# Four-layer network of retention, mLSTM and chunked RWKV sequence mixing

A Trainium2 kernel in Tile, and a series of changes to it. Each change is traced through the code, then its result is given.

`run` applies `retention`, `mlstm`, `rwkv` and `retention` again to the activation `self.X`, and streams the weights in through `self.nc.sync.dma_start`. In `rk_core` the RWKV layer runs as a software pipeline: `ORDER` interleaves the stages `P`, `G`, `H`, `I`, `J`, `T` and `A` over eight values of `n`, each with four units of 64 tokens (two chunks, two directions) for four head pairs. PE forms the products in PSUM tiles such as `g2`, `ps` and `pp`, ScalarE and VectorE move them to SBUF rings, and `step` carries the state `S` from chunk to chunk. `gram` places its 64-row tiles with `o = 64 * (h ^ p // 2)`, so inside one PSUM bank each half of the partitions is written by one row tile, and `step` loads `V` with the same swap of halves. Tile derives all semaphores from the reads and writes of the tiles.

## The inputs

The reference program's inputs, by name, type and shape:

~~~text
x: float32 [1, 256, 1024]
c: float32 [1, 1024]
ctx: float32 [1, 256, 1024]
c_ctx: float32 [1024]
ada_w: float32 [4, 1024, 3072]
ada_b: float32 [4, 3072]
ln_g: float32 [4, 1024]
ln_b: float32 [4, 1024]
ret_w_in: float32 [2, 1024, 6144]
ret_decay: float32 [2, 2, 4]
ret_w_out: float32 [2, 2048, 1024]
ml_w_in: float32 [1, 1024, 4096]
ml_conv_w: float32 [1, 3, 2048]
ml_conv_b: float32 [1, 2048]
ml_w_qkv: float32 [1, 3, 512, 4, 4]
ml_gate_w: float32 [1, 2, 6144, 8]
ml_gate_b: float32 [1, 2, 8]
ml_skip: float32 [1, 2048]
ml_gn_g: float32 [1, 2048]
ml_w_out: float32 [1, 2048, 1024]
rk_mix: float32 [1, 6, 1024]
rk_w_rkvg: float32 [1, 4, 1024, 1024]
rk_w0: float32 [1, 2, 1024]
rk_w1: float32 [1, 2, 1024, 64]
rk_w2: float32 [1, 2, 64, 1024]
rk_a0: float32 [1, 2, 1024]
rk_a1: float32 [1, 2, 1024, 64]
rk_a2: float32 [1, 2, 64, 1024]
rk_k_k: float32 [1, 1024]
rk_k_a: float32 [1, 1024]
rk_r_k: float32 [1, 16, 64]
rk_gn_g: float32 [1, 1024]
rk_gn_b: float32 [1, 1024]
rk_w_out: float32 [1, 1024, 1024]
~~~

## The kernel

This version passes the check below. Parts that the changes do not touch are left out, as marked.

~~~python
from contextlib import ExitStack
import numpy as np
import concourse.bass as bass
import concourse.tile as tile
from concourse import mybir
F32 = mybir.dt.float32
F32R = mybir.dt.float32r
PSUM = bass.MemoryType.PSUM
DRAM = bass.MemoryType.DRAM
ACT = mybir.ActivationFunctionType
OP = mybir.AluOpType
D = 1024
KT = D // 128
T = 512
HALF = 256
ALPHA = (2.0 * 4) ** 0.25
LN_EPS = 1e-5
HEAD_EPS = 1e-6
GN_EPS = 64e-5
CTX, LAT = 0, 1
QSLOTS = dict(q=6, lnsq=2, lnt=2)
FILL = (1, 1, 0, 1, 1, 1, 0)
MSEQ = "Z0 Z2 F0 S0 X Z4 Z3 Z1 Z5 Z7 V0 R0 Z6 A F1 A W0 S1 V1 O0 F2 R1 W1 O1 A S2 V2 A R2 A F3 W2 S3 V3 R3 A W3 O2"
STN, FPM = 12, 2
LNV = (0, 1, 4)
S1, S2, GSTEP = 1, 2, 4
CS, AKN, GN, WN, RBN, KBN = 8, 8, 4, 4, 5, 2
ENG = (0, 0, 1, 1, 1, 0, 0, 0)
EARLY, FIN = 0, 3
TPW = 2, 4, 4
UPS = ()
ORDER = "P0 P1 G0 G1 G2 G3 H0 H1 H2 H3 I0 J0 A0 T0-1 T1-1 T2-1 T3-1"
CS2 = {"th": 2}
RET_SLOTS = dict(v=(8, "vh vl qh sg"), z=(5, "zl"), colb=(1, "colb"), m=(3, "mself mtmp"), p=(1, "p32"), s=(29, ""), lnpart=(1, "lnpart"))
ADA3 = 0, 0, 0, 0, 0, 0, 1, 6
REST = 12, 3, 0, 0
ML_SLOTS = dict(x=(8, "xc"), sd=(7, "sd sq gq gc"), s=(5, ""), w=(5, "xmr W rd dm"), wqk=(2, "wqkh lss ngm"), v=(9, "vh vl xcs szt xm gwt"), wv=(1, "wv"))
M1_SLOTS = dict(z=(12, "zh zl ng"), m=(4, "szr wqkl"), xm=(3, "acc cv Wl colb lnpart rxm"))
def f(ap):
    return ap.bitcast(F32)
class Norm:
# ... lines 42 to 56 left out
    def add(self, c):
        net, nc, x = self.net, self.net.nc, self.x[c]
        if c == 0:
            ps = net.pt("ps", HALF)
            nc.tensor.matmul(ps, net.ones, x, start=True, stop=True)
            self.m0 = net.q("lnm0")
            nc.scalar.activation(self.m0, ps, ACT.Copy, scale=1.0 / 128)
            self.sums = net.pt("ps")
        nc.vector.tensor_tensor(out=x, in0=x, in1=self.m0, op=OP.subtract)
        q = net.q("lnsq")
        nc.scalar.activation(q, x, ACT.Square)
        j = c % 4
        for n, src in enumerate((x, q)):
            nc.tensor.matmul(self.sums[32 * j:32 * j + 32, n * HALF:n * HALF + HALF], net.ones[:, 0:32], src,
                             start=c < 4 and n == 0, stop=c >= 4 and n == 1, tile_position=(0, 32 * j))
    def stats(self):
        net, nc, i, st = self.net, self.net.nc, self.i, self.st
        col = net.pq.tile([128, 6], F32, tag="lncol", bufs=2, name="lncol")
        dm, v, rs = col[:, 0:2], col[:, 4:6], col[:, 2:4]
        part, pc = net.t("lnpart"), net.pt("ps", 4)
        nc.scalar.activation(part, self.sums, ACT.Copy, scale=1.0 / 32)
        for n in range(4):
            nc.tensor.matmul(pc[:, n:n + 1], part[:, n * 128:n * 128 + 128], net.ones[:, 0:1], start=True, stop=True)
        nc.scalar.activation(col[:, 0:4], pc, ACT.Copy, scale=1.0 / D)
        nc.vector.tensor_tensor(out=v, in0=dm, in1=dm, op=OP.mult)
# ... lines 82 to 87 left out
    def finish(self):
        net, nc, i, st, x = self.net, self.net.nc, self.i, self.st, self.x
        sl = slice(st * HALF, st * HALF + HALF)
        for k in range(KT):
# ... lines 92 to 101 left out
            else:
                nc.scalar.activation(net.hH[k][:, sl], t, ACT.Identity, bias=b)
                nc.vector.scalar_tensor_tensor(out=net.hL[k][:, sl], in0=t, scalar=b, in1=f(net.hH[k][:, sl]), op0=OP.add, op1=OP.subtract)
        if i < net.nl - 1 and (st == LAT or i < 2):
            net.late.append(self)
    def late(self):
        nc = self.net.nc
        for k in range(KT):
            x = self.x[k]
            nc.gpsimd.tensor_tensor(out=x, in0=x, in1=self.rs, op=OP.mult)
            nc.gpsimd.tensor_scalar(out=x, in0=x, scalar1=self.cs[:, 2, k:k + 1], scalar2=self.cs[:, 3, k:k + 1], op0=OP.mult, op1=OP.add)
class Net:
    def __init__(self, es, tc, a, out, nlayers=4):
# ... lines 115 to 125 left out
        c = lambda name, *shape: self.const.tile([128, *shape], F32, name=name)
# ... lines 127 to 142 left out
        self.X = [self.px.tile([128, T], F32, tag=f"x{k}", name=f"x{k}") for k in range(KT)]
# ... lines 144 to 146 left out
    def rsqrt(self, out, x):
        self.nc.gpsimd.tensor_tensor(out=out, in0=x, in1=self.nhalf[:, 0:x.shape[-1]], op=OP.pow)
    def pool(self, es, name, bufs, **kw):
        return es.enter_context(self.tc.tile_pool(name=name, bufs=bufs, **kw))
    def filler(self, n=0):
        if self.fill and FILL[n]:
            self.ada(*self.fill.pop(0))
    def run_late(self):
        for ln in self.late:
            ln.late()
        self.late = []
    def open_pw(self, name, bufs=(3, 4, 4), side="right"):
        self.pw_bufs = bufs
        self.pw_es = ExitStack()
        self.pw = self.pool(self.pw_es, "pw" + name, 3, side=side)
    def open_po(self, name):
        self.po_es = ExitStack()
        self.po = self.pool(self.po_es, "po" + name, 4, space=PSUM)
    def open_slots(self, es, name, groups, side="left"):
        pool = self.pool(es, name, 1, side=side)
        self.groups.update({n: (pool, tag, bufs) for tag, (bufs, names) in groups.items() for n in names.split() + [""] * (tag == "s")})
    def t(self, name, dt=F32, n=512):
        pool, tag, bufs = self.groups.get(name) or self.groups[""]
        t = pool.tile([128, 512], dt, tag=tag, bufs=bufs, name=name)
        return t if n == 512 else t[:, 0:n]
    def q(self, name, n=HALF):
        tag = name if name in QSLOTS else "q"
        t = self.pq.tile([128, HALF], F32, tag=tag, bufs=QSLOTS[tag], name=name)
        return t if n == HALF else t[:, 0:n]
    def new_h(self, i=0):
        if i == 2:
            self.h32 = self.ph.tile([128, KT, 512], F32, tag="A", name="h32")
            return
        self.hA = self.ph.tile([128, KT, 512], F32R, tag="A", name="hA")
        self.hB = self.ph.tile([128, KT, 512], F32R, tag="B", name="hB")
        self.hH = [self.hA[:, k] for k in range(KT)]
        self.hL = [self.hB[:, k] for k in range(KT)]
    def pt(self, tag, n=512):
        pool = self.po if tag == "po" else self.psum
        t = pool.tile([128, 512], F32, tag=tag, name=tag)
        return t if n == 512 else t[:, 0:n]
    def raw(self, src, n):
        t = self.pw.tile([128, 1024], F32, tag="wraw", bufs=self.pw_bufs[0], name="wraw")
        self.nc.sync.dma_start(t.rearrange("p (k n) -> p k n", n=n), src)
        return t
    def split(self, t, n):
        nc = self.nc
        h = self.pw.tile([128, 1024], F32R, tag="wh", bufs=self.pw_bufs[1], name="wh")
        l = self.pw.tile([128, 1024], F32R, tag="wl", bufs=self.pw_bufs[2], name="wl")
        nc.scalar.activation(h, t, ACT.Copy)
        self.nsplit += 1
        (nc.gpsimd if self.nsplit % 4 in self.psplit else nc.vector).tensor_tensor(out=l, in0=t, in1=f(h), op=OP.subtract)
        r = lambda x: x.rearrange("p (k n) -> p k n", n=n)
        return r(h), r(l)
    def unit(self, w, n0, n=256, lo=0, hi=None):
        src = w[:, n0:n0 + n].rearrange("(k p) n -> p k n", p=128)
        out = []
        g = 1024 // n
        for k0 in range(lo, hi or src.shape[1], g):
            h, l = self.split(self.raw(src[:, k0:k0 + g], n), n)
            out += [(h[:, k], l[:, k]) for k in range(g)]
        return out
    def mm3(self, ps, lhs, rhs, start=True, stop=True):
        mm = self.nc.tensor.matmul
        mm(ps, lhs[0], rhs[0], start=start, stop=False)
        mm(ps, lhs[0], rhs[1], start=False, stop=False)
        mm(ps, lhs[1], rhs[0], start=False, stop=stop)
    def proj(self, w, c, lo, hi):
        ps = self.pt("pp", hi - lo)
        s = slice(c * 128, c * 128 + 128)
        for k in range(KT):
            self.mm3(ps, (w[k][0][:, s], w[k][1][:, s]), (self.hH[k][:, lo:hi], self.hL[k][:, lo:hi]), k == 0, k == KT - 1)
        return ps
    def first_proj(self, jobs, by_k=False, po=4):
        out = [self.pt("po" if n < po else "pp", T - lo) for n, (_, _, lo) in enumerate(jobs)]
        if by_k:
# ... lines 223 to 234 left out
        return out
    def halves(self, src, h, l, eng=None):
        self.nc.scalar.activation(h, src, ACT.Copy)
        (eng or self.nc.vector).tensor_tensor(out=l, in0=src, in1=f(h), op=OP.subtract)
        return h, l
    def ada(self, i, pieces, nb=4, slots=None):
        nc = self.nc
        if i not in self.mods:
            self.mods[i] = self.const.tile([128, 24, 2], F32, name=f"mod{i}")
# ... lines 244 to 261 left out
    def shift(self, i, k, st):
        return self.mods[i][:, k, st:st + 1]
    def scale1(self, i, k, st):
        return self.mods[i][:, 8 + k, st:st + 1]
    def gate(self, i, k, st):
        return self.mods[i][:, 16 + k, st:st + 1]
    def make_h(self, i, k, st, src, s, b):
        nc = self.nc
        sl = slice(st * HALF, st * HALF + HALF)
        out = self.h32[:, k, sl] if i == 2 else self.q("hfull")
        nc.vector.tensor_scalar(out=out, in0=src, scalar1=s, scalar2=b, op0=OP.mult, op1=OP.add)
        if i != 2:
            h, l = self.hH[k][:, sl], self.hL[k][:, sl]
            nc.scalar.activation(h, out, ACT.Copy)
            (nc.gpsimd if k % 2 else nc.vector).tensor_tensor(out=l, in0=out, in1=f(h), op=OP.subtract)
    def start(self):
        nc = self.nc
        units = self.first = [[], []]
        with ExitStack() as es:
            ps = self.pool(es, "st", 1, side="right")
            def raw(src, n):
                t = ps.tile([128, 1024], F32, tag="raw", bufs=STN, name="raw")
                nc.sync.dma_start(t.rearrange("p (k n) -> p k n", n=n), src)
                return t
# ... lines 286 to 298 left out
    def add_out(self, i, c, st, ps):
        sl = slice(st * HALF, st * HALF + HALF)
        x = self.X[c][:, sl]
        self.nc.vector.scalar_tensor_tensor(out=x, in0=ps, scalar=self.gate(i, c, st), in1=x, op0=OP.mult, op1=OP.add)
    def out_rows(self, i, w, r0, z, lo0, streams, units=None):
        units = units or [self.unit(w[r0:r0 + 512], u * 256) for u in range(4)]
        last = r0 + 512 == w.shape[0]
# ... lines 306 to 330 left out
        if last:
            norms[0].stats()
            norms[0].finish()
    def log_sigmoid_(self, x, tl):
        nc = self.nc
        e, s, s2, p = tl("lse"), tl("lss"), tl("lsq"), tl("lsp")
# ... lines 337 to 355 left out
    def columns(self, ps, parts):
        for n, (t, x) in enumerate(parts):
            self.nc.tensor.matmul(ps[:, t:t + 1], x, self.ones[:, 0:1], start=n == 0, stop=n == len(parts) - 1)
    def rows(self, col, n, tag="ps"):
        b = self.t("colb", n=n)
        self.nc.vector.tensor_copy(b.rearrange("p (t m) -> p t m", m=128), col.unsqueeze(2).broadcast_to([128, n // 128, 128]))
        ps = self.pt(tag, n)
        for t in range(n // 128):
            self.nc.tensor.matmul(ps[:, t * 128:t * 128 + 128], b[:, t * 128:t * 128 + 128], self.ident, start=True, stop=True)
        return ps
    def rsqrt_rows(self, squares, n, scale, eps, tag="ps"):
        nc = self.nc
        m = n // 128
        col = self.pq.tile([128, 4], F32, tag="col", bufs=2, name="col")[:, 0:m]
        pc = self.pt(tag, m)
        self.columns(pc, [(t, x[:, t * 128:t * 128 + 128]) for x in squares for t in range(m)])
        nc.scalar.activation(col, pc, ACT.Identity, scale=scale, bias=eps)
        self.rsqrt(col, col)
        return self.rows(col, n, tag)
    def retention(self, i, j):
# ... lines 376 to 378 left out
        with ExitStack() as es:
            cst = self.pool(es, f"rc{i}", 1)
            c = lambda name, *shape: cst.tile([128, *shape], F32, name=name)
# ... lines 382 to 399 left out
            def first(h):
                qk, v = self.ret_qk(h, *args), []
                self.ret_v(h, v, 0, w_in)
                return qk, v
# ... lines 404 to 461 left out
    def ret_values(self, h, qk, v, w_in, w_out, streams, rope, w384, lg, lgx):
# ... lines 463 to 466 left out
        P = []
# ... lines 468 to 514 left out
    def mlstm(self, i, j):
        nc, a = self.nc, self.a
        w_in, w_out = a["ml_w_in"][j], a["ml_w_out"][j]
        with ExitStack() as es:
# ... lines 519 to 523 left out
            c = lambda name, *shape: cst.tile(list(shape), F32, name=name)
# ... lines 525 to 544 left out
            def gate_load(g):
                gwt[g] = [self.t("gwt") for _ in range(3)]
                for x in range(3):
                    nc.sync.dma_start(gwt[g][x].rearrange("p (k n) -> p k n", n=128), a["ml_wT"][x][:, 4 * g:4 * g + 4])
            xcd = self.dram.tile([8, 128, T], F32, name="xcd")
            xm, xc, gwt = [], [], {}
            xmd = self.dram.tile([16, 128, T], F32, name="xmd")
# ... lines 552 to 588 left out
            sz = [self.dram.tile([128, T], F32, name=f"sz{k}") for k in range(16)]
            xd = [self.dram.tile([128, T], F32, name=f"xe{k}") for k in range(KT)]
# ... lines 591 to 613 left out
            def S(h):
                st["s", h] = self.ml_scores(h, st["f", h], *cols[1:])
            def V(h):
                st["v", h] = self.ml_v(h, xmd)
            def R(h):
                st["r", h] = self.ml_rd(st["s", h][1])
            def W(h):
                st["z", h] = self.ml_values(h, st["s", h][0], st["r", h], st["v", h], gng, sz, xc, skip)
            def O(h):
                self.out_rows(i, w_out, 512 * h, st["z", h], 0, (CTX, LAT))
            def X(_):
                self.X = [self.px.tile([128, T], F32, tag=f"x{k}", name=f"x{k}") for k in range(KT)]
                for k in range(KT):
                    nc.sync.dma_start(self.X[k], xd[k])
            def A(_):
                self.filler()
# ... lines 630 to 633 left out
    def ml_gates(self, gps, sel, gb, cst):
# ... lines 635 to 646 left out
        B, G = r("B"), r("G")
        def scan(out, x, op, other):
            nc.vector.tensor_tensor_scan(out=out[0:32], data0=other[0:32], data1=x[0:32], initial=0.0, op0=op[0], op1=op[1])
            yield
            init = 0.0
            for s in (slice(0, HALF), slice(HALF, T)):
                rv = lambda t: t[32:64, s][:, ::-1]
                nc.vector.tensor_tensor_scan(out=rv(out), data0=rv(other), data1=rv(x), initial=init, op0=op[0], op1=op[1])
                init = out[32:64, s.start:s.start + 1]
            yield
# ... lines 657 to 662 left out
        dg = self.dram.tile([64, T], F32, name="dg")
        nc.sync.dma_start(dg, G)
        cols = []
        for t, nm in ((ig, "gcol"), (B, "ecol")):
            col = cst.tile([128, 4, 64], F32, name=nm)
# ... lines 668 to 673 left out
    def ml_front(self, h, xc, dg, masks):
# ... lines 675 to 686 left out
        if h:
            hA = self.ph.tile([128, KT, 512], F32R, tag="A", name="mA")
            hB = self.ph.tile([128, KT, 512], F32R, tag="B", name="mB")
            xt, ut = ([(t[:, c], t[:, 4 + c]) for c in range(4)] for t in (hA, hB))
        else:
            xt = [(self.t("zh", F32R), self.t("zl", F32R)) for c in range(4)]
            ut = [[self.px.tile([128, T], F32R, tag=f"x{2 * c + n}", name="mu") for n in range(2)] for c in range(4)]
# ... lines 694 to 714 left out
    def ml_scores(self, h, parts, gcol, ecol):
        nc = self.nc
        x, u, ng, ngm = parts
        SD = {}
# ... lines 719 to 757 left out
        den = self.pq.tile([128, 8], F32, tag="den", bufs=2, name="den")
# ... lines 759 to 764 left out
    def ml_rd(self, den):
        out = []
        for d in range(2):
            r = self.t("rd")
            self.nc.scalar.activation(r, self.rows(den[:, 4 * d:4 * d + 4], T), ACT.Copy)
            out.append(r)
        return out
    def ml_v(self, h, xmd):
# ... lines 773 to 776 left out
        for jt in range(4):
# ... lines 778 to 784 left out
            nm = self.pq.tile([128, 1], F32, tag="nm", bufs=4, name="nm")
# ... lines 786 to 791 left out
    def ml_values(self, h, SD, rd, v, gng, sz, xc, skip):
# ... lines 793 to 800 left out
        for jt in range(4):
# ... lines 802 to 804 left out
            W = self.t("W", n=n)
# ... lines 806 to 837 left out
    def spans(jt, d):
        if jt < 2:
            return [slice(jt * 128, T)] if d == 0 else [slice(0, T)] if jt else [slice(0, 128), slice(HALF, T)]
        return [slice(jt * 128, T)] if d == 0 else [slice(HALF, jt * 128 + 128)]
    def rwkv(self, i, j):
        nc, a = self.nc, self.a
        mm = nc.tensor.matmul
        with ExitStack() as es:
            prk = self.pool(es, "rk", 1)
            c = lambda name, *shape: prk.tile([128, *shape], F32, name=name)
            K = {}
# ... lines 849 to 854 left out
            def load(names):
                for nm, _ in names:
                    nc.sync.dma_start(K[nm], a["rk_" + nm])
            def load_rest():
                load(consts[4:])
                nc.vector.tensor_scalar(out=K["ka2"], in0=K["ka"], scalar1=-1.0, scalar2=2.0, op0=OP.mult, op1=OP.add)
                for nm in ("w0", "a0", "rk"):
                    nc.vector.tensor_scalar(out=K[nm], in0=K[nm], scalar1=0.5, scalar2=None, op0=OP.mult)
# ... lines 863 to 868 left out
            B = {nm: self.dram.tile([8, 128, T], F32, name="m" + nm) for nm in ("k", "kk", "r", "g", "z")}
            B["V"] = self.dram.tile([T, D], F32, name="mV")
            xd = [self.dram.tile([128, T], F32, name=f"xd{p}") for p in range(8)]
# ... lines 872 to 898 left out
    def rk_pair(self, tag):
        return [self.t(tag, F32R) for _ in range(2)]
    def rk_project(self, K, B, p1, p0, load_rest):
        nc, a = self.nc, self.a
        mm = nc.tensor.matmul
        cs = lambda name: p0.tile([128, 4, 128], F32, tag="cs", bufs=CS, name=name).rearrange("p q t -> p (q t)")
        h = self.h32
        xx = self.ph.tile([128, KT, 512], F32, tag="B", name="xx")
# ... lines 907 to 934 left out
        def mixed(m, k, sl=slice(0, T)):
            t = self.t("rxm")[:, sl]
            nc.vector.scalar_tensor_tensor(out=t, in0=xx[:, k, sl], scalar=K["mix"][:, m, k:k + 1], in1=h[:, k, sl], op0=OP.mult, op1=OP.add)
            return t
        def mix_split(m, sl=slice(0, T)):
            if sl.start == 0:
                hs = [self.rk_pair("szr") for _ in range(2)]
                for pool, tag, n in ((p0, "AD0", 1024), (p1, "W0", 1536), (p1, "W1", 1536)):
                    t = pool.tile([128, n], F32R, tag=tag, bufs=1, name="xk")
# ... lines 944 to 948 left out
        def lora(sl):
            for ps, (m, out, fn), w in zip(lps, loras, lw):
                for k in range(KT):
                    mm(ps[:, sl], w[:, k], mixed(m, k, sl), start=k == 0, stop=k == KT - 1)
                nc.scalar.activation(out[:, sl], ps[:, sl], fn)
        w = a["rk_w_rkvg"]
        loras = (1, K["tw"], ACT.Tanh), (4, K["ta"], ACT.Copy)
        lw = [p0.tile([128, KT, 128], F32, tag=tag, bufs=1, name="lw") for tag in ("LS", "O2")]
# ... lines 957 to 963 left out
        first = self.first_proj([(x, cc, 0) for x in wu for cc in range(2)])
        lps = [self.pt("ps") for _ in loras]
        lora(slice(0, T))
        for u in range(0, 4, 2):
            kk, nps = [], self.pt("ps")
            for p in range(2 * u, 2 * u + 4):
                if u and p % 2 == 0:
                    wk = self.unit(w[1], p * 128)
                ps = self.proj(wk, p % 2, 0, T) if u else first[p]
                t, t2 = cs("kt"), p1.tile([128, 768], F32, tag="AK", bufs=4, name="kkt")[:, 0:512]
# ... lines 974 to 979 left out
                j = 32 * (p % 4)
                mm(nps[j:j + 32], K["hs32"], s, start=True, stop=True, tile_position=(0, j))
            rn = cs("rn")
            nc.scalar.activation(rn, nps, ACT.Sqrt)
            nc.vector.tensor_scalar(out=rn, in0=rn, scalar1=1e-12, scalar2=None, op0=OP.max)
            nc.vector.reciprocal(rn, rn)
            for p in range(2 * u, 2 * u + 4):
                ps = self.pt("ps")
                j = 32 * (p % 4)
                mm(ps, K["hb32"][j:j + 32], rn[j:j + 32], start=True, stop=True, tile_position=(j, 0))
                t = kk[p % 4]
                nc.vector.tensor_tensor(out=t, in0=t, in1=ps, op=OP.mult)
                nc.sync.dma_start(B["kk"][p], t)
        return h, xx
    def rk_rest(self, K, B, xd, h, xx, few, pairs):
# ... lines 995 to 997 left out
        def mix(m):
            hs = []
            for k in range(KT):
                t = self.t("rxm")
                nc.vector.scalar_tensor_tensor(out=t, in0=xx[:, k], scalar=K["mix"][:, m, k:k + 1], in1=h[:, k], op0=OP.mult, op1=OP.add)
                hs.append(self.halves(t, *pairs[m](k)))
            return hs
        def keep(fn, ps, dst):
            for c in range(0, ps.shape[-1], 256):
                ev[0] += 1
                t = few[ev[0] % len(few)]
                nc.scalar.activation(t, ps[:, c:c + 256], fn)
                nc.sync.dma_start(dst[:, c:c + 256], t)
        def by_feature(hs, w, fn, dst):
            for u in range(4):
                wu = self.unit(w, u * 256)
                for cc in range(2):
                    ps = self.pt("pp")
                    s = slice(cc * 128, cc * 128 + 128)
                    for k in range(KT):
# ... lines 1018 to 1028 left out
        for u in range(4):
            wu = self.unit(w[2], u * 256)
            for tt in range(4):
                ps = self.pt("pp", 256)
                s = slice(tt * 128, tt * 128 + 128)
                for k in range(KT):
# ... lines 1035 to 1040 left out
    def rk_core(self, es, e0, K, B, xd, h, xx, p1, p0):
        nc = self.nc
        mm = nc.tensor.matmul
        pg = self.pool(es, "g2", 1, space=PSUM)
        pool = {}
        tl = lambda tag, n, *shape: pool.get(tag, p1).tile([128, *shape], F32, tag=tag, bufs=n, name=tag)
        def slot(name):
            p, tag, n = pool.get(name) or (p0, "cs", CS)
            return p.tile([128, 4, 128], F32, tag=tag, bufs=n, name=name)
        fin = lambda name: pool["fin"].tile([128, 4, 128], F32, tag="fin", bufs=FIN, name=name)
        bank = lambda tag: self.pt(tag).rearrange("p (q t) -> p q t", q=4)
        two = lambda: pg.tile([128, 4, 256], F32, tag="g2", bufs=2, name="g2")
        copy = lambda o, x: nc.scalar.activation(o, x, ACT.Copy)
        vcopy = lambda o, x: nc.vector.tensor_copy(o, x)
        cat = lambda t: t.rearrange("p h t -> p (h t)")
        class Ring:
            def __init__(self, tiles, init=lambda t: None):
                self.t, self.n, self.init = [], 0, init
                self.more(tiles)
            def more(self, tiles):
                self.t += tiles
                for t in tiles:
                    self.init(t)
            def next(self):
                self.n += 1
                return self.t[(self.n - 1) % len(self.t)]
        zero = lambda t: (nc.gpsimd if ENG[4] else nc.vector).memset(t, 0.0)
        own = lambda p, name, ms, *shape: [p.tile([128, *shape], F32, name=f"{name}{m}") for m in ms]
        few = [self.q(nm) for nm, n in QSLOTS.items() for _ in range(n)]
        f32r = lambda p, tag, n, cols: p.tile([128, cols], F32R, tag=tag, bufs=n, name=tag)
        def spare(k):
            if k < 2:
                return [f32r(p1, "AK", 4, 768)[:, 0:512] for _ in range(2)]
            if k < 5:
                t = f32r(p0, ("AD0", "LS", "O2")[k - 2], 1, 1024)
                return t[:, 0:512], t[:, 512:1024]
            if k < 7:
                return [self.px.tile([128, 512], F32R, tag=f"x{2 * k - 6 + n}", name="xv") for n in range(2)]
            return self.rk_pair("zh")
# ... lines 1080 to 1083 left out
        pa = self.ph.tile([128, 4, 2, 4, 2, 64], F32, tag="A", name="bdA")
        pb = self.ph.tile([128, 8, 4, 2, 64], F32, tag="B", name="bdB")
        rb, rk = Ring([pa[:, m] for m in (0, 1)], zero), Ring([pa[:, m] for m in (2, 3)][:KBN], zero)
        rV, rR = [Ring([pb[:, m] for m in ms], zero) for ms in ((0, 1), (2, 3))]
        M = pb[:, 4:8].rearrange("p u q h t -> p (u q) h t")
# ... lines 1089 to 1091 left out
        rW = Ring([p1.tile([128, 4, 2, 192], F32, tag=f"W{m}", bufs=1, name=f"W{m}") for m in range(2)], lambda t: nc.gpsimd.tensor_copy(
            t[:, :, :, 128:192], K["II"].unsqueeze(1).unsqueeze(1).broadcast_to([128, 4, 2, 64])))
        rRB = Ring([self.px.tile([128, 4, 128], F32, tag=f"x{m}", name=f"RB{m}") for m in range(4)])
        rL = Ring(own(p0, "eL", range(2), 4, 2, 65), lambda t: nc.vector.memset(t[:, :, :, 0:1], 1.0))
        block = lambda tag: p0.tile([128, 32, 32], F32, tag=tag, bufs=1, name=tag)
        rA = Ring([block("AD0")], zero)
        rAK = Ring([p1.tile([128, 4, 192], F32, tag="AK", bufs=4, name="AK") for _ in range(4)])
        S = {}
        Y, bon = {}, {}
        heads = [(h, slice(64 * h, 64 * h + 64)) for h in range(2)]
        hrk = p1.tile([128, 8, 32], F32, name="hrk")
        for p in range(8):
            nc.vector.tensor_scalar(out=hrk[:, p], in0=K["hs32"], scalar1=K["rk"][:, p:p + 1], scalar2=None, op0=OP.mult)
        c0 = -0.5 * float(np.exp(-0.5))
        E_L, E_B, E_K, E_Y, E_V = [nc.gpsimd if x else nc.vector for x in ENG[:3] + ENG[6:8]]
        qcopy = copy if ENG[5] & 1 else vcopy
        gcopy = copy if ENG[5] & 2 else vcopy
        if ENG[3]:
            vcopy = copy
        chunk = lambda d, s: s if d == 0 else (3 - s if s < 4 else 11 - s)
        def prep(d, s0, hf):
            lo = 64 * min(chunk(d, s0), chunk(d, s0 + 1))
            tok, P = slice(lo, lo + 128), slice(4 * hf, 4 * hf + 4)
            tile_ = lo // 128
            st = lambda t: t.rearrange("p q (s t) -> p q s t", s=2)
            rev = (lambda t: t) if d == 0 else (lambda t: t[:, :, ::-1])
            def load(nm):
                t = slot(nm)
                nc.sync.dma_start(t, B[nm][P, :, tok].rearrange("q p t -> p q t"))
                return t
            kk, k, r_ = load("kk"), load("k"), load("r")
            z = two().rearrange("p (x q) (y t) -> p x (q y) t", x=2, y=2)
            for p in range(4):
                gp = 4 * hf + p
                for x, (w, tt) in enumerate((("w2", "tw"), ("a2", "ta"))):
                    r = slice(64 * (d ^ x), 64 * (d ^ x) + 64)
                    mm(z[:, x, p], K[w][r, gp * 128:gp * 128 + 128], K[tt][r, tok], start=True, stop=True, tile_position=(r.start, 0))
            em, th = slot("em"), slot("th")
            L = em
# ... lines 1131 to 1139 left out
            nc.scalar.activation(em, L, ACT.Exp, scale=-c0, bias=K["nln2"])
            Dc = tl("Dc", 6, 2, 4, 2)
            for h in range(2):
                nc.gpsimd.tensor_copy(Dc[64:128, h].unsqueeze(3), eL[64 * h:64 * h + 64, :, :, 64:65])
            nc.vector.scalar_tensor_tensor(out=W[:, :, :, 0:64], in0=st(rev(kk)), scalar=-1.0, in1=eL[:, :, :, 0:64], op0=OP.mult, op1=OP.mult)
            nc.vector.scalar_tensor_tensor(out=kk, in0=th, scalar=1.0, in1=kk, op0=OP.add, op1=OP.mult)
            bb, kb = rb.next(), rk.next()
            for h in range(2):
                r = slice(64 * h, 64 * h + 64)
                E_B.tensor_tensor(out=bb[r, :, :, h].rearrange("p s q t -> p q s t"), in0=st(rev(kk))[r], in1=st(em)[r], op=OP.mult)
            rs, es_ = (st(r_), eL[:, :, :, 1:65]) if d == 0 else (st(r_)[:, :, ::-1], eL[:, :, :, 64:0:-1])
            nc.vector.tensor_tensor(out=W[:, :, :, 64:128], in0=rs, in1=es_, op=OP.mult)
# ... lines 1152 to 1158 left out
            for h in range(2):
                r = slice(64 * h, 64 * h + 64)
                E_K.tensor_tensor(out=kb[r, :, :, h].rearrange("p s q t -> p q s t"), in0=kv[r], in1=ev[r], op=OP.mult)
            nc.gpsimd.tensor_tensor(out=kd, in0=kd, in1=r_, op=OP.mult)
            return [dict(d=d, s=s0 + x, hf=hf, ch=chunk(d, s0 + x), W=W[:, :, x], bb=bb[:, x], kb=kb[:, x], Dc=Dc[64:128, :, :, x], P=P, kr=(kd, tile_) if x else None)
                    for x in range(2)]
        def gram(g, x, W):
            for p in (0, 2, 1, 3):
                for h, r in heads:
                    o = 64 * (h ^ p // 2)
                    mm(g[o:o + 64, p, 0:192], x[r, p, h], W[r, p], start=True, stop=True, tile_position=(64 * h, o))
        def grams1(u, b0, AD):
            d, W = u["d"], u["W"]
            g = two()
            gram(g, u["bb"], W)
            off = u["off"] = roff.next()
            for q in range(4):
                r, half = slice(32 * q, 32 * q + 32), q % 2
                (vcopy if half else copy)(AD[r, :, b0:b0 + 4].rearrange("p t q -> p q t"), g[r, :, 32 * half:32 * half + 32])
            for h in range(2):
                r = slice(64 * h, 64 * h + 32)
                copy(off[r], g[r, :, 32:64])
            t = u["RB"] = rRB.next()
            nc.vector.tensor_tensor(out=t[:, :, 0:64], in0=g[:, :, 64:128], in1=K["mrb"][:, d].unsqueeze(1).broadcast_to([128, 4, 64]), op=OP.mult)
            copy(t[:, :, 64:128], g[:, :, 128:192])
        def grams2(u):
            d, W = u["d"], u["W"]
            g = two()
            gram(g, u["kb"], W)
            if u["kr"]:
                kr, tile_ = u["kr"]
                key, o = (tile_, u["hf"]), g[:, 2:4, 192:256]
                for p in range(4):
                    j = slice(32 * p, 32 * p + 32)
                    mm(o[j], hrk[:, 4 * u["hf"] + p], kr[:, p], start=True, stop=True, tile_position=(0, 32 * p))
                if key not in bon:
                    bon[key] = p1.tile([128, 2, 64], F32, tag="bon", bufs=4, name="bon")
                    copy(bon[key], o)
                else:
                    nc.vector.tensor_tensor(out=bon[key], in0=bon[key], in1=o, op=OP.add)
            t = u["AK"] = rAK.next()
            nc.vector.tensor_tensor(out=t[:, :, 0:128], in0=g[:, :, 0:128], in1=K["mak"][:, d].unsqueeze(1).broadcast_to([128, 4, 128]), op=OP.mult)
            copy(t[:, :, 128:192], g[:, :, 128:192])
        def solve(n, AD):
            LS = p0.tile([128, 1056], F32, tag="LS", bufs=1, name="LS")
# ... lines 1204 to 1214 left out
            A = LS.rearrange("p (k x) -> p k x", x=528)[:, :, 0:512].rearrange("p k (a b) -> p k a b", b=32)
            for s in range(1, 15):
                m = 15 - s
                t = p0.tile([128, 112], F32, tag="sol", bufs=1, name="sol")[:, 0:2 * m * s].rearrange("p (k a b) -> p k a b", k=2, b=s)
                nc.vector.tensor_tensor(out=t, in0=A[:, :, s + 1:16, s:s + 1].broadcast_to([128, 2, m, s]), in1=A[:, :, s:s + 1, 0:s].broadcast_to([128, 2, m, s]), op=OP.mult)
                nc.vector.tensor_tensor(out=A[:, :, s + 1:16, 0:s], in0=A[:, :, s + 1:16, 0:s], in1=t, op=OP.add)
            nc.vector.memset(flat[:, ::33], 1.0)
            O1 = AD
            nc.vector.transpose(fl(O1), flat)
            nc.vector.transpose(O2, flat.rearrange("p (t s) -> p s t", t=32))
            return O1, O2, los
        def whole(units, O1, O2, los):
            quarters = [(32 * q, slice(32 * q, 32 * q + 32)) for q in range(4)]
            part = lambda name: tl(name, 1, 16, 32)
            wide = lambda: bank("ps").rearrange("p q t -> p (q t)").rearrange("p (b t) -> p b t", t=32)
            ps, Pm = wide(), part("Pm")
            for b in range(16):
                for o, r in quarters:
                    mm(ps[r, b], los[b // 8][r, :, b % 8], O2[r, :, b], start=True, stop=True, tile_position=(o, o))
            nc.vector.tensor_tensor(out=Pm, in0=ps, in1=K["m16"][:, 2].unsqueeze(1).broadcast_to([128, 16, 32]), op=OP.add)
            ps, MT = wide(), part("MT")
            for b in range(16):
                for o, r in quarters:
                    mm(ps[r, b], O1[r, :, b], Pm[r, b], start=True, stop=True, tile_position=(o, o))
            for q, (o, r) in enumerate(quarters):
                (vcopy if q % 2 else copy)(M[r, :, q // 2, 32 * (q % 2):32 * (q % 2) + 32], ps[r])
            ps = wide()
            for b in range(16):
                for o, r in quarters:
                    mm(ps[r, b], Pm[r, b], O1[r, :, b], start=True, stop=True, tile_position=(o, o))
            copy(MT, ps)
            ps, Q = wide(), part("Pm")
            low = [(64 * h, slice(64 * h, 64 * h + 32), 64 * h + 32, slice(64 * h + 32, 64 * h + 64)) for h in range(2)]
            for b in range(16):
                for h, (o, r, o2, r2) in enumerate(low):
                    mm(ps[r2, b], units[b // 4]["off"][r, b % 4], M[r, b, h, 0:32], start=True, stop=True, tile_position=(o, o2))
            for h, (o, r, o2, r2) in enumerate(low):
                (qcopy if h else copy)(Q[r2], ps[r2])
            ps = wide()
            for b in range(16):
                for o, r, o2, r2 in low:
                    mm(ps[r2, b], MT[r2, b], Q[r2, b], start=True, stop=True, tile_position=(o2, o2))
            for h, (o, r, o2, r2) in enumerate(low):
                (qcopy if h else copy)(M[r2, :, h, 0:32], ps[r2])
            for m in (0, 2):
                pair = [bank("ps") for _ in range(2)]
                for x in range(2):
                    for p in (0, 2, 1, 3):
                        for h, r in heads:
                            o = 64 * (h ^ p // 2)
                            mm(pair[p // 2][o:o + 64, 2 * x + p % 2], M[r, 4 * (m + x) + p, h], units[m + x]["RB"][r, p], start=True, stop=True, tile_position=(64 * h, o))
                G = tl("G", GN // 2, 2, 4, 128)
                for y, ps in enumerate(pair):
                    (gcopy if y else copy)(G[:, :, 2 * y:2 * y + 2], ps.rearrange("p (x q) t -> p x q t", x=2))
                for x in range(2):
                    units[m + x]["G"] = G[:, x]
        yseen = {}
        def step(u):
            d, s, hf, ch, W, AK, G = u["d"], u["s"], u["hf"], u["ch"], u["W"], u["AK"], u["G"]
            s0 = S[d, hf]
            V = rV.next()
            src = B["V"][64 * ch:64 * ch + 64].rearrange("s (p h f) -> s p h f", p=8, h=2)[:, u["P"]]
            for h in range(2):
                for q in range(2):
                    o = 64 * (h ^ q)
                    nc.sync.dma_start(V[o:o + 64, 2 * q:2 * q + 2, h], src[:, 2 * q:2 * q + 2, h])
            ps = bank("pp")
            for p in range(4):
                mm(ps[0:64, p], AK[:, p, 0:64], cat(V[:, p]), start=True, stop=s == 0)
                if s:
                    mm(ps[0:64, p], W[:, p, 0:64], cat(s0[:, p]), start=False, stop=True)
            R = rR.next()
            for h in range(2):
                (copy if h else vcopy)(R[64 * h:64 * h + 64, :, h], ps[0:64, :, 64 * h:64 * h + 64])
            f_ = bank("pp")
            m = 64 if s == 7 else 128
            for p in range(4):
                mm(f_[0:m, p], AK[:, p, 64:64 + m], cat(V[:, p]), start=True, stop=False)
                if s:
                    mm(f_[0:m, p], W[:, p, 64:64 + m], cat(s0[:, p]), start=False, stop=False)
                mm(f_[0:m, p], G[:, p, 0:m], cat(R[:, p]), start=False, stop=True)
            if s < 7:
                for h in range(2):
                    nc.vector.tensor_tensor(out=s0[64 * h:64 * h + 64, :, h], in0=f_[64:128, :, 64 * h:64 * h + 64],
                                            in1=u["Dc"][:, h].unsqueeze(2).broadcast_to([64, 4, 64]), op=OP.mult)
            key = ch // 2, hf
            if key not in Y:
                Y[key] = pool["Y"].tile([128, 4, 128], F32, tag=f"Y{ch // 2 % 2}{hf}", bufs=1, name="Y")
            y = Y[key][ch % 2 * 64:ch % 2 * 64 + 64]
            yseen[key] = yseen.get(key, ()) + (ch,)
            if yseen[key].count(ch) == 1:
                copy(y, f_[0:64])
            else:
                nc.vector.tensor_tensor(out=y, in0=f_[0:64], in1=y, op=OP.add)
            if len(yseen[key]) == 4:
                finish(*key)
        end = dict(z=[], last={})
        def early():
            e0.close()
            self.open_pw("t", TPW, "left")
            end["units"] = [self.unit(self.a["rk_w_out"][0:512], u * 256) for u in range(4)]
            t = end["z"][0]
            for p in range(8):
# ... lines 1318 to 1320 left out
            self.X = [self.px.tile([128, 512], F32, tag=f"x{k}", name=f"x{k}") for k in range(KT)]
            for k in range(KT):
                nc.sync.dma_start(self.X[k], xd[k])
        def finish(j, hf):
            P, tok = slice(4 * hf, 4 * hf + 4), slice(128 * j, 128 * j + 128)
            y = Y[j, hf].rearrange("p q (h j) -> p (q h) j", h=2)
            mu, sq, rs = tl("mu", 2, 8), fin("ysq").rearrange("p q (h j) -> p (q h) j", h=2), tl("rs", 2, 8)
            b3 = lambda t: t.unsqueeze(2).broadcast_to([128, 8, 64])
            nc.vector.tensor_reduce(out=mu, in_=y, axis=mybir.AxisListType.X, op=OP.add)
# ... lines 1330 to 1336 left out
            v, sg = fin("v"), fin("g")
            nc.sync.dma_start(cat(v), B["V"][tok, 512 * hf:512 * hf + 512])
            nc.sync.dma_start(sg, B["g"][P, :, tok].rearrange("q p t -> p q t"))
            bt = bank("ps")[:, 0, 0:8]
            mm(bt.rearrange("p (q h) -> p q h", h=2), bon[j, hf].rearrange("p s t -> p (s t)"),
               self.ident.rearrange("p (q c) -> p q c", c=32)[:, :, 0:2], start=True, stop=True)
            bc = tl("bc", 2, 8)
            copy(bc, bt)
            v3 = v.rearrange("p q (h j) -> p (q h) j", h=2)
            E_V.tensor_tensor(out=v3, in0=v3, in1=b3(bc), op=OP.mult)
            o, bn = bank("ps"), bank("ps")
            for p in range(4):
                mm(o[:, p], Y[j, hf][:, p], self.ident, start=True, stop=True)
            for p in range(4):
                mm(bn[:, p], v[:, p], self.ident, start=True, stop=True)
            z = fin("z") if j < 2 or not hf else K["w2"][:, 512 * (j - 2):512 * (j - 1)].rearrange("p (q t) -> p q t", q=4)
            for p in range(4):
# ... lines 1354 to 1361 left out
            else:
                if not end["z"]:
                    t = self.ph.tile([128, 4, 2, 512], F32R, tag="A", name="z0")
# ... lines 1365 to 1367 left out
        U, AD, O = {}, {}, {}
        def P(n, d):
            u = prep(d, n // 2 * 2, n % 2)
            U.setdefault(n, [None] * 4)[d::2] = u
            if n == 0:
                first(REST[1 + d])
        def G(n, m):
            if n not in AD:
                AD[n] = rA.next()
            grams1(U[n][m], 4 * m, AD[n])
        def H(n, m):
            grams2(U[n][m])
        def I(n, m):
            O[n] = solve(n, AD[n])
            if n == 0:
                first(99)
                second()
        def J(n, m):
            whole(U[n], *O[n])
        def T(n, m):
            step(U[n][m])
            if n == 7 and m == EARLY:
                early()
        def A(n, m):
            if self.nl > 3:
                self.ada(3, range(ADA3[n - 1] if n else 0, ADA3[n]), 4, (raw, 512, lambda: two().rearrange("p q t -> p (q t)"), lambda: few[8]))
        def second():
            self.m1_es.close()
            self.pw_es.close()
            p2 = self.pool(es, "c2", 1, side="right")
            for nm in ("fin", "Y", "G", "mu", "rs", "bc", "Pm", "MT"):
                pool[nm] = p2
            for names, n in CS2.items():
                for nm in names.split():
                    pool[nm] = p2, names, n
            rW.more(own(p2, "W", range(2, WN), 4, 2, 192))
            rRB.more(own(p2, "RB", range(RBN), 4, 128))
            rA.more(own(p2, "AD", range(1, 2), 32, 32))
            rAK.more(own(p2, "AK", range(4, AKN), 4, 192))
            for d in range(2):
                for hf in range(2):
                    S[d, hf] = p2.tile([128, 4, 2, 64], F32, name=f"S{d}{hf}")
                    zero(S[d, hf])
        def raw(src, n):
            t = slot("adaw")
            nc.sync.dma_start(cat(t).rearrange("p (k n) -> p k n", n=n), src)
            return cat(t)
        stages = dict(P=P, G=G, H=H, I=I, J=J, T=T, A=A)
        for n in range(-1, 10):
            for x in ORDER.split():
                m = n + int(x[2:] or 0)
                if 0 <= m < 8:
                    stages[x[0]](m, int(x[1]))
        return end["units"], [(end["z"][0][:, p, 0], end["z"][0][:, p, 1]) for p in range(4)], few[4:8], end["last"]
    def run(self):
        for i in range(self.nl):
            (self.retention, self.mlstm, self.rwkv)[i % 3](i, i // 3)
        self.m1_es.close()
        self.pw_es.close()
        self.po_es.close()
def host(inp):
# ... lines 1429 to 1448 left out
    rope = np.zeros((128, 2, 2, HALF), np.float32)
    for ci, pos in enumerate((t // 64, t % 64)):
        ang = inv[:, None] * pos[None, :].astype(np.float32)
        rope[0:64, ci, 0] = rope[64:128, ci, 0] = np.cos(ang)
# ... lines 1453 to 1463 left out
    a["ml_cw"] = c(n["ml_conv_w"][0].reshape(3, 16, 128).transpose(2, 0, 1))
    for nm, src in (("ml_cb", "ml_conv_b"), ("ml_skip", "ml_skip"), ("ml_gng", "ml_gn_g")):
        a[nm] = c(n[src][0].reshape(16, 128).T)
    gw = np.zeros((128, 3, 16, 32), np.float32)
# ... lines 1468 to 1503 left out
def kernel(**inputs):
# ... lines 1505 to 1508 left out
    a = {k: nc.dram_tensor(k, v.shape, F32, kind="ExternalInput").ap() for k, v in arrays.items()}
    o = {"outT": nc.dram_tensor("outT", (D, HALF), F32, kind="ExternalOutput").ap()}
# ... lines 1511 to 1515 left out
~~~

## The check

Each version is built for the chip and then run in the instruction-level simulator with its race detector on. The run must end, and the outputs must be finite and agree with the reference within bounds. A version can fail by a data race (a PSUM bank conflict among them), a semaphore race, a deadlock, NaN or inf, wrong values, a read of memory that it has not written, or a refusal by the build. The simulator fills memory that was never written with NaN and refuses most reads of bytes that still belong to an earlier tile. Tile gives a tile its slot at its first write; tiles of one tag take their slots in the order in which the code first writes them, while other ready work may be reordered; a deadlock over slots is found when the kernel is built.

## Change 1, to the kernel above

This one passes the check and is taken as given; some later changes start from it.

~~~diff
--- before.py
+++ after.py
@@ -1098,7 +1098,6 @@
         rAK = Ring([p1.tile([128, 4, 192], F32, tag="AK", bufs=4, name="AK") for _ in range(4)])
         S = {}
         Y, bon = {}, {}
-        heads = [(h, slice(64 * h, 64 * h + 64)) for h in range(2)]
         hrk = p1.tile([128, 8, 32], F32, name="hrk")
         for p in range(8):
             nc.vector.tensor_scalar(out=hrk[:, p], in0=K["hs32"], scalar1=K["rk"][:, p:p + 1], scalar2=None, op0=OP.mult)
@@ -1162,15 +1161,11 @@
             nc.gpsimd.tensor_tensor(out=kd, in0=kd, in1=r_, op=OP.mult)
             return [dict(d=d, s=s0 + x, hf=hf, ch=chunk(d, s0 + x), W=W[:, :, x], bb=bb[:, x], kb=kb[:, x], Dc=Dc[64:128, :, :, x], P=P, kr=(kd, tile_) if x else None)
                     for x in range(2)]
-        def gram(g, x, W):
-            for p in (0, 2, 1, 3):
-                for h, r in heads:
-                    o = 64 * (h ^ p // 2)
-                    mm(g[o:o + 64, p, 0:192], x[r, p, h], W[r, p], start=True, stop=True, tile_position=(64 * h, o))
         def grams1(u, b0, AD):
             d, W = u["d"], u["W"]
             g = two()
-            gram(g, u["bb"], W)
+            for p in range(4):
+                mm(g[:, p, 0:192], cat(u["bb"][:, p]), W[:, p], start=True, stop=True)
             off = u["off"] = roff.next()
             for q in range(4):
                 r, half = slice(32 * q, 32 * q + 32), q % 2
@@ -1184,7 +1179,8 @@
         def grams2(u):
             d, W = u["d"], u["W"]
             g = two()
-            gram(g, u["kb"], W)
+            for p in range(4):
+                mm(g[:, p, 0:192], cat(u["kb"][:, p]), W[:, p], start=True, stop=True)
             if u["kr"]:
                 kr, tile_ = u["kr"]
                 key, o = (tile_, u["hf"]), g[:, 2:4, 192:256]
@@ -1256,28 +1252,20 @@
                     mm(ps[r2, b], MT[r2, b], Q[r2, b], start=True, stop=True, tile_position=(o2, o2))
             for h, (o, r, o2, r2) in enumerate(low):
                 (qcopy if h else copy)(M[r2, :, h, 0:32], ps[r2])
-            for m in (0, 2):
-                pair = [bank("ps") for _ in range(2)]
-                for x in range(2):
-                    for p in (0, 2, 1, 3):
-                        for h, r in heads:
-                            o = 64 * (h ^ p // 2)
-                            mm(pair[p // 2][o:o + 64, 2 * x + p % 2], M[r, 4 * (m + x) + p, h], units[m + x]["RB"][r, p], start=True, stop=True, tile_position=(64 * h, o))
-                G = tl("G", GN // 2, 2, 4, 128)
-                for y, ps in enumerate(pair):
-                    (gcopy if y else copy)(G[:, :, 2 * y:2 * y + 2], ps.rearrange("p (x q) t -> p x q t", x=2))
-                for x in range(2):
-                    units[m + x]["G"] = G[:, x]
+            for m, u in enumerate(units):
+                ps = bank("ps")
+                for p in range(4):
+                    mm(ps[:, p], cat(M[:, 4 * m + p]), u["RB"][:, p], start=True, stop=True)
+                u["G"] = tl("G", GN, 4, 128)
+                (gcopy if m % 2 else copy)(u["G"], ps)
         yseen = {}
         def step(u):
             d, s, hf, ch, W, AK, G = u["d"], u["s"], u["hf"], u["ch"], u["W"], u["AK"], u["G"]
             s0 = S[d, hf]
             V = rV.next()
-            src = B["V"][64 * ch:64 * ch + 64].rearrange("s (p h f) -> s p h f", p=8, h=2)[:, u["P"]]
             for h in range(2):
-                for q in range(2):
-                    o = 64 * (h ^ q)
-                    nc.sync.dma_start(V[o:o + 64, 2 * q:2 * q + 2, h], src[:, 2 * q:2 * q + 2, h])
+                r = slice(64 * h, 64 * h + 64)
+                nc.sync.dma_start(V[r, :, h], B["V"][64 * ch:64 * ch + 64].rearrange("s (p h f) -> s p h f", p=8, h=2)[:, u["P"], h])
             ps = bank("pp")
             for p in range(4):
                 mm(ps[0:64, p], AK[:, p, 0:64], cat(V[:, p]), start=True, stop=s == 0)
~~~

## Change 2, on top of change 1

~~~diff
--- before.py
+++ after.py
@@ -1098,6 +1098,7 @@
         rAK = Ring([p1.tile([128, 4, 192], F32, tag="AK", bufs=4, name="AK") for _ in range(4)])
         S = {}
         Y, bon = {}, {}
+        heads = [(h, slice(64 * h, 64 * h + 64)) for h in range(2)]
         hrk = p1.tile([128, 8, 32], F32, name="hrk")
         for p in range(8):
             nc.vector.tensor_scalar(out=hrk[:, p], in0=K["hs32"], scalar1=K["rk"][:, p:p + 1], scalar2=None, op0=OP.mult)
@@ -1266,14 +1267,14 @@
             for h in range(2):
                 r = slice(64 * h, 64 * h + 64)
                 nc.sync.dma_start(V[r, :, h], B["V"][64 * ch:64 * ch + 64].rearrange("s (p h f) -> s p h f", p=8, h=2)[:, u["P"], h])
-            ps = bank("pp")
-            for p in range(4):
-                mm(ps[0:64, p], AK[:, p, 0:64], cat(V[:, p]), start=True, stop=s == 0)
-                if s:
-                    mm(ps[0:64, p], W[:, p, 0:64], cat(s0[:, p]), start=False, stop=True)
+            ps = self.pt("pp", 256).rearrange("p (q f) -> p q f", q=4)
+            for n, (x, y) in enumerate(((AK, V), (W, s0))[:2 if s else 1]):
+                for p in range(4):
+                    for h, r in heads:
+                        mm(ps[r, p], x[r, p, 0:64], y[r, p, h], start=n == 0 and p == 0, stop=n == (s > 0) and p == 3, tile_position=(64 * h, 64 * h))
             R = rR.next()
-            for h in range(2):
-                (copy if h else vcopy)(R[64 * h:64 * h + 64, :, h], ps[0:64, :, 64 * h:64 * h + 64])
+            for h, r in heads:
+                (copy if h else vcopy)(R[r, :, h], ps[r])
             f_ = bank("pp")
             m = 64 if s == 7 else 128
             for p in range(4):
~~~

This change computes the first product of `step` per head in 64×64 array tiles, so `ps` holds each head on its own partitions and `R` is copied from there. Two things are to be checked: whether the single `start` per head at `p == 0` leaves every column of `ps` correctly overwritten or accumulated, and whether `AK`, `V`, `W` and `s0` each hold head `h` on the rows `r`.

`ps` is 4 × 64 fp32 columns of one bank, and `tile_position=(64 * h, 64 * h)` makes row tile h the only writer of partitions 64h to 64h+63. By the Trainium skill's PSUM page, a starting matmul clears written-bits over the whole bank, but only in the quadrants it writes. Head 0's start at `p == 0` clears quadrants 0 and 1, and head 1's clears 2 and 3. Matmuls complete in program order, so `p` 1 to 3 of the first pass find clear bits and overwrite, and the `(W, s0)` pass, taken when `s` is above 0, finds set bits and adds.

`rk` zeroes its tiles and `prep` fills `kb[r, :, :, h]`, so `cat(u["kb"][:, p])` gives head `h` on `AK` rows 64h to 64h+63. The load writes `V[r, :, h]`. `W` takes its rows from `kk`, whose rows `r` go to head `h` of `bb`, and the state is written at `s0[64 * h:64 * h + 64, :, h]`. All four hold head `h` on `r`, and `R[r, :, h]` receives the values it had.

Verdict: it passes the check.

Result: the version passed the check.

## Change 3, on top of change 1

~~~diff
--- before.py
+++ after.py
@@ -1098,6 +1098,7 @@
         rAK = Ring([p1.tile([128, 4, 192], F32, tag="AK", bufs=4, name="AK") for _ in range(4)])
         S = {}
         Y, bon = {}, {}
+        heads = [(h, slice(64 * h, 64 * h + 64)) for h in range(2)]
         hrk = p1.tile([128, 8, 32], F32, name="hrk")
         for p in range(8):
             nc.vector.tensor_scalar(out=hrk[:, p], in0=K["hs32"], scalar1=K["rk"][:, p:p + 1], scalar2=None, op0=OP.mult)
@@ -1161,6 +1162,11 @@
             nc.gpsimd.tensor_tensor(out=kd, in0=kd, in1=r_, op=OP.mult)
             return [dict(d=d, s=s0 + x, hf=hf, ch=chunk(d, s0 + x), W=W[:, :, x], bb=bb[:, x], kb=kb[:, x], Dc=Dc[64:128, :, :, x], P=P, kr=(kd, tile_) if x else None)
                     for x in range(2)]
+        def gram(g, x, W):
+            for p in range(4):
+                for h, r in heads:
+                    o = 64 * (h ^ p % 2)
+                    mm(g[o:o + 64, p, 0:192], x[r, p, h], W[r, p], start=True, stop=True, tile_position=(64 * h, o))
         def grams1(u, b0, AD):
             d, W = u["d"], u["W"]
             g = two()
@@ -1179,8 +1185,7 @@
         def grams2(u):
             d, W = u["d"], u["W"]
             g = two()
-            for p in range(4):
-                mm(g[:, p, 0:192], cat(u["kb"][:, p]), W[:, p], start=True, stop=True)
+            gram(g, u["kb"], W)
             if u["kr"]:
                 kr, tile_ = u["kr"]
                 key, o = (tile_, u["hf"]), g[:, 2:4, 192:256]
@@ -1255,7 +1260,9 @@
             for m, u in enumerate(units):
                 ps = bank("ps")
                 for p in range(4):
-                    mm(ps[:, p], cat(M[:, 4 * m + p]), u["RB"][:, p], start=True, stop=True)
+                    for h, r in heads:
+                        o = 64 * (h ^ p % 2)
+                        mm(ps[o:o + 64, p], M[r, 4 * m + p, h], u["RB"][r, p], start=True, stop=True, tile_position=(64 * h, o))
                 u["G"] = tl("G", GN, 4, 128)
                 (gcopy if m % 2 else copy)(u["G"], ps)
         yseen = {}
@@ -1263,9 +1270,11 @@
             d, s, hf, ch, W, AK, G = u["d"], u["s"], u["hf"], u["ch"], u["W"], u["AK"], u["G"]
             s0 = S[d, hf]
             V = rV.next()
+            src = B["V"][64 * ch:64 * ch + 64].rearrange("s (p h f) -> s p h f", p=8, h=2)
             for h in range(2):
-                r = slice(64 * h, 64 * h + 64)
-                nc.sync.dma_start(V[r, :, h], B["V"][64 * ch:64 * ch + 64].rearrange("s (p h f) -> s p h f", p=8, h=2)[:, u["P"], h])
+                for odd in range(2):
+                    o = 64 * (h ^ odd)
+                    nc.sync.dma_start(V[o:o + 64, odd::2, h], src[:, u["P"].start + odd:u["P"].stop:2, h])
             ps = bank("pp")
             for p in range(4):
                 mm(ps[0:64, p], AK[:, p, 0:64], cat(V[:, p]), start=True, stop=s == 0)
~~~

This change gives `grams2` and the `G` product per-head tiled matmuls whose output halves swap at odd `p`, and loads `V` with the same swap. Two things are to be checked: whether `AK` and `V` place each head in the same half at every `p`, and whether the rows of `G` at odd `p` belong to the same head as the rows of `R` they multiply.

`gram` sends head `h` to `o = 64 * (h ^ p % 2)`, and the load writes `V[o:o + 64, odd::2, h]` with `o = 64 * (h ^ odd)`. `AK` and `V` agree at all four `p`.

`grams1` still multiplies by `cat(u["bb"][:, p])`, so `RB` keeps head `h` in half `h`. The `G` product writes to `o`, which at odd `p` puts head 0 on partitions 64–127, while `R` has head 0 on 0–63. That gives wrong values, but in stage `T` and visible only in the final comparison.

Stage `H` comes earlier. `g` is `[128, 4, 256]` fp32, 1 KiB per `p`, so `p` 0 and 1 share one 2 KiB bank. In `grams2`, `p` 0 with head 1 runs at tile position (64, 64) and writes partitions 64–127. The next matmul, `p` 1 with head 0, runs at (0, 64) and writes partitions 64–127 of the same bank, 192 columns each. The Trainium skill's PSUM page says different row tiles may not access one bank together and software must separate them. These two follow each other on PE with no wait between, and queue order does not keep them apart: a data race.

Verdict: it fails with a data race.

Result: the version failed with a data race.

~~~text
PsumBankConflict: PSUM bank conflict (core 0): PE WRITE(g2_10960) and the earlier PE WRITE(g2_10960) both use PSUM bank 4, partitions 64-95, and nothing orders them: the earlier instruction is PE instruction #6170 and engine PE is only synchronized with PE instructions through #6157. PSUM collision: two Tensor Engine matmuls from different row tiles (stationary operands at SBUF partitions 64 and 0, tiling mode 64x64) write the same PSUM bank quadrant (partitions 64-127 and 64-127) without ordering. The PE array runs different row tiles of one tiling mode concurrently; on trn2 this is NRT error 1004 (PSUM_COLLISION) at 4 or more fp32 columns per matmul and silently wrong sums at 1-2 columns. Order the two with a semaphore wait, or put them on different banks. (neuron-cc's scheduler fences such pairs, in a pass concourse does not run; Tile serializes the accesses to each PSUM bank.)
[cut]
~~~

## Change 4, on top of change 2

~~~diff
--- before.py
+++ after.py
@@ -1271,17 +1271,21 @@
             for n, (x, y) in enumerate(((AK, V), (W, s0))[:2 if s else 1]):
                 for p in range(4):
                     for h, r in heads:
-                        mm(ps[r, p], x[r, p, 0:64], y[r, p, h], start=n == 0 and p == 0, stop=n == (s > 0) and p == 3, tile_position=(64 * h, 64 * h))
+                        q = h ^ p % 2 if n == 0 else h
+                        half = slice(64 * q, 64 * q + 64)
+                        mm(ps[r, p], x[half, p, 0:64], y[half, p, h], start=n == 0 and p == 0, stop=n == (s > 0) and p == 3, tile_position=(64 * q, 64 * h))
             R = rR.next()
             for h, r in heads:
                 (copy if h else vcopy)(R[r, :, h], ps[r])
             f_ = bank("pp")
             m = 64 if s == 7 else 128
             for p in range(4):
-                mm(f_[0:m, p], AK[:, p, 64:64 + m], cat(V[:, p]), start=True, stop=False)
-                if s:
-                    mm(f_[0:m, p], W[:, p, 64:64 + m], cat(s0[:, p]), start=False, stop=False)
-                mm(f_[0:m, p], G[:, p, 0:m], cat(R[:, p]), start=False, stop=True)
+                mm(f_[0:m, p], AK[:, p, 64:64 + m], cat(V[:, p]), start=p == 0, stop=False)
+            for n, (x, c, y) in enumerate(((W, 64, s0), (G, 0, R))[0 if s else 1:]):
+                for p in range(4):
+                    for o in range(0, m, 64):
+                        for h, r in heads:
+                            mm(f_[o:o + 64, p, 64 * h:64 * h + 64], x[r, p, c + o:c + o + 64], y[r, p, h], start=False, stop=n == (s > 0) and p == 3 and h == 1, tile_position=(64 * h, o))
             if s < 7:
                 for h in range(2):
                     nc.vector.tensor_tensor(out=s0[64 * h:64 * h + 64, :, h], in0=f_[64:128, :, 64 * h:64 * h + 64],
~~~

This change makes `step` read `AK` and `V` from half `h ^ p % 2`, and splits the `W` and `G` terms of `f_` into per-head tiles. Two things are to be checked: whether `AK` and `V` both hold head `h` in that half at odd `p`, and whether every tile of `f_` accumulates correctly with `start` only at `p == 0` and both row tiles writing its partitions.

In the version it starts from, `grams2` uses `cat(u["kb"][:, p])`, so `AK` has head `h` on half `h` at every `p`, and the load fills `V[r, :, h]`. At `p` 1 the new code takes head 0 from half 1, where block 0 of `V` holds the zeros set by `rV`. The `AK` term of `ps` is lost at odd `p`, a fault that shows only in the compared values.

`f_` fills one 2 KiB bank. `start=p == 0` clears its bits and later `p` overwrite, so the accumulation is right. Yet for one `o`, tiles (0, o) and (64, o) both write partitions `o` to `o + 63` of that bank, which is a collision.

`step` issues the loop over `ps` before `f_`, and that loop breaks first. At `p` 0, head 0 runs at tile position (0, 0) and writes partitions 0–63. At `p` 1, head 0 has `q` 1, runs at (64, 0) and writes partitions 0–63 of the same bank. PE runs different row tiles concurrently, and both matmuls stand in one loop with no wait between them. Two row tiles write the same quadrants of one bank unordered.

Verdict: it fails with a data race.

Result: the version failed with a data race.

~~~text
PsumBankConflict: PSUM bank conflict (core 0): PE WRITE(pp_12198) and the earlier PE WRITE(pp_12198) both use PSUM bank 2, partitions 0-31, and nothing orders them: the earlier instruction is PE instruction #6551 and engine PE is only synchronized with PE instructions through #6406. PSUM collision: two Tensor Engine matmuls from different row tiles (stationary operands at SBUF partitions 0 and 64, tiling mode 64x64) write the same PSUM bank quadrant (partitions 0-63 and 0-63) without ordering. The PE array runs different row tiles of one tiling mode concurrently; on trn2 this is NRT error 1004 (PSUM_COLLISION) at 4 or more fp32 columns per matmul and silently wrong sums at 1-2 columns. Order the two with a semaphore wait, or put them on different banks. (neuron-cc's scheduler fences such pairs, in a pass concourse does not run; Tile serializes the accesses to each PSUM bank.)
[cut]
~~~

## Change 5, on top of change 2

~~~diff
--- before.py
+++ after.py
@@ -1162,11 +1162,15 @@
             nc.gpsimd.tensor_tensor(out=kd, in0=kd, in1=r_, op=OP.mult)
             return [dict(d=d, s=s0 + x, hf=hf, ch=chunk(d, s0 + x), W=W[:, :, x], bb=bb[:, x], kb=kb[:, x], Dc=Dc[64:128, :, :, x], P=P, kr=(kd, tile_) if x else None)
                     for x in range(2)]
+        def gram(g, x, W):
+            for p in range(4):
+                for h, r in heads:
+                    o = 64 * (h ^ p % 2)
+                    mm(g[o:o + 64, p, 0:192], x[r, p, h], W[r, p], start=True, stop=True, tile_position=(64 * h, o))
         def grams1(u, b0, AD):
             d, W = u["d"], u["W"]
             g = two()
-            for p in range(4):
-                mm(g[:, p, 0:192], cat(u["bb"][:, p]), W[:, p], start=True, stop=True)
+            gram(g, u["bb"], W)
             off = u["off"] = roff.next()
             for q in range(4):
                 r, half = slice(32 * q, 32 * q + 32), q % 2
@@ -1180,8 +1184,7 @@
         def grams2(u):
             d, W = u["d"], u["W"]
             g = two()
-            for p in range(4):
-                mm(g[:, p, 0:192], cat(u["kb"][:, p]), W[:, p], start=True, stop=True)
+            gram(g, u["kb"], W)
             if u["kr"]:
                 kr, tile_ = u["kr"]
                 key, o = (tile_, u["hf"]), g[:, 2:4, 192:256]
@@ -1256,7 +1259,9 @@
             for m, u in enumerate(units):
                 ps = bank("ps")
                 for p in range(4):
-                    mm(ps[:, p], cat(M[:, 4 * m + p]), u["RB"][:, p], start=True, stop=True)
+                    for h, r in heads:
+                        o = 64 * (h ^ p % 2)
+                        mm(ps[o:o + 64, p], M[r, 4 * m + p, h], u["RB"][r, p], start=True, stop=True, tile_position=(64 * h, o))
                 u["G"] = tl("G", GN, 4, 128)
                 (gcopy if m % 2 else copy)(u["G"], ps)
         yseen = {}
@@ -1271,17 +1276,21 @@
             for n, (x, y) in enumerate(((AK, V), (W, s0))[:2 if s else 1]):
                 for p in range(4):
                     for h, r in heads:
-                        mm(ps[r, p], x[r, p, 0:64], y[r, p, h], start=n == 0 and p == 0, stop=n == (s > 0) and p == 3, tile_position=(64 * h, 64 * h))
+                        q = h ^ p % 2 if n == 0 else h
+                        half = slice(64 * q, 64 * q + 64)
+                        mm(ps[r, p], x[half, p, 0:64], y[half, p, h], start=n == 0 and p == 0, stop=n == (s > 0) and p == 3, tile_position=(64 * q, 64 * h))
             R = rR.next()
             for h, r in heads:
                 (copy if h else vcopy)(R[r, :, h], ps[r])
             f_ = bank("pp")
             m = 64 if s == 7 else 128
             for p in range(4):
-                mm(f_[0:m, p], AK[:, p, 64:64 + m], cat(V[:, p]), start=True, stop=False)
-                if s:
-                    mm(f_[0:m, p], W[:, p, 64:64 + m], cat(s0[:, p]), start=False, stop=False)
-                mm(f_[0:m, p], G[:, p, 0:m], cat(R[:, p]), start=False, stop=True)
+                mm(f_[0:m, p], AK[:, p, 64:64 + m], cat(V[:, p]), start=p == 0, stop=False)
+            for n, (x, c, y) in enumerate(((W, 64, s0), (G, 0, R))[0 if s else 1:]):
+                for p in range(4):
+                    for o in range(0, m, 64):
+                        for h, r in heads:
+                            mm(f_[o:o + 64, p, 64 * h:64 * h + 64], x[r, p, c + o:c + o + 64], y[r, p, h], start=False, stop=n == (s > 0) and p == 3 and h == 1, tile_position=(64 * h, o))
             if s < 7:
                 for h in range(2):
                     nc.vector.tensor_tensor(out=s0[64 * h:64 * h + 64, :, h], in0=f_[64:128, :, 64 * h:64 * h + 64],
~~~

This change moves `grams1`, `grams2` and the `G` product to per-head tiles whose output halves swap at odd `p`, and adapts the matmuls of `step`. Two things are to be checked: whether different row tiles may write the same bank and partitions of `g`, `ps` and `f_` as ordered here, and whether the load of `V` puts each head in the half that `AK` uses at odd `p`.

`two()` gives `g` the shape `[128, 4, 256]` in fp32, 1 KiB per `p`, so `p` 0 and 1 lie in one 2 KiB bank. Stage `G` calls `gram(g, u["bb"], W)` first. At `p` 0, head 1 has `o` 64 and tile position (64, 64); it writes partitions 64–127. The next matmul is `p` 1, head 0: `o` is again 64, the tile position (0, 64), the partitions 64–127 of the same bank, 192 columns wide. PE runs different row tiles concurrently, and nothing between these two neighbours of one loop makes PE wait.

`ps` and `f_` have the same pattern, for instance tiles (0, 0) and (64, 0) on partitions 0–63, but `ORDER` places `G` before `T`.

The load of `V` is still `V[r, :, h]`, head `h` in half `h`, while `AK` now swaps at odd `p`. `step` reads half `h ^ 1` of `V` there, where block `h` holds zeros from `rV`. That loses the `AK` term of `ps`, but values are compared only after the run. The race in `grams1` is met first.

Verdict: it fails with a data race.

Result: the version failed with a data race.

~~~text
PsumBankConflict: PSUM bank conflict (core 0): PE WRITE(g2_10908) and the earlier PE WRITE(g2_10908) both use PSUM bank 4, partitions 64-95, and nothing orders them: the earlier instruction is PE instruction #6112 and engine PE is only synchronized with PE instructions through #6054. PSUM collision: two Tensor Engine matmuls from different row tiles (stationary operands at SBUF partitions 64 and 0, tiling mode 64x64) write the same PSUM bank quadrant (partitions 64-127 and 64-127) without ordering. The PE array runs different row tiles of one tiling mode concurrently; on trn2 this is NRT error 1004 (PSUM_COLLISION) at 4 or more fp32 columns per matmul and silently wrong sums at 1-2 columns. Order the two with a semaphore wait, or put them on different banks. (neuron-cc's scheduler fences such pairs, in a pass concourse does not run; Tile serializes the accesses to each PSUM bank.)
[cut]
~~~

## Change 6, to the kernel above

~~~diff
--- before.py
+++ after.py
@@ -1184,7 +1184,8 @@
         def grams2(u):
             d, W = u["d"], u["W"]
             g = two()
-            gram(g, u["kb"], W)
+            for p in range(4):
+                mm(g[:, p, 0:192], cat(u["kb"][:, p]), W[:, p], start=True, stop=True)
             if u["kr"]:
                 kr, tile_ = u["kr"]
                 key, o = (tile_, u["hf"]), g[:, 2:4, 192:256]
~~~

This change makes `grams2` issue four full 128-row matmuls over `cat(u["kb"][:, p])` in place of its call to `gram`, while `grams1` and `step` stay as they are. Two things are to be checked: whether the other-head blocks of `kb` are zero when read, and whether the rows of `AK` for each `p` match the half in which `step` loads each head of `V`.

`kb` comes from the ring `rk`, whose tiles pass through `zero`, and `prep` fills `kb[r, :, :, h]`, where `r` is head `h`'s 64 rows. The other head's blocks stay 0. The 128-row contraction therefore sums only head `h`'s features into output rows 64h to 64h+63, and it does so at all four `p`. The first place holds, and with one row tile no two matmuls collide.

`AK` copies `g` row for row, so head 0 sits on partitions 0–63 and head 1 on 64–127 for `p` 0 to 3. `step` loads `V[o:o + 64, 2 * q:2 * q + 2, h]` with `o = 64 * (h ^ q)`. For `q` 0 that matches. For `q` 1, meaning `p` 2 and 3, head 0 goes to partitions 64–127 and head 1 to 0–63.

At `p` 2, `mm(ps[0:64, p], AK[:, p, 0:64], cat(V[:, p])` multiplies head 0's values by head 1's scores, and the reverse. `f_` repeats this from column 64 on. Half of the head pairs send finite but wrong sums into output and state.

Verdict: it gives wrong values.

Result: the version gave wrong values.

~~~text
output 0 (1, 256, 1024): relative error 9.449e-01 (under 2e-2 is asked for); farthest at (0, 167, 1007): 2.6985456943511963 for -6.109625816345215
~~~
